# A change to a kernel

A Trainium2 kernel in Tile. Each change is traced through the code before it is run; then its result is given, and at the end why.

## The inputs

From the reference program:

~~~python
D_MODEL = 2048
BATCH = 1
SEQ = 512
DEPTH = 1
H_A = 8
DQK_A = 128
DV_A = 256
D_A = H_A * DV_A
QK_A = H_A * DQK_A
CHUNK = 64
CONV_K = 4
H_B = 16
D_NOPE = 128
D_ROPE = 64
D_HQK = D_NOPE + D_ROPE
D_VB = 128
D_B = H_B * D_VB
Q_LORA = 512
KV_LORA = 512
Q_BLOCK = 128
ROPE_THETA = 10000.0
EPS = 1e-6
NEG_INF = -1e30
SPLIT_SIZES = (QK_A, QK_A, D_A, D_A, H_A, H_A, D_A, Q_LORA, KV_LORA, D_ROPE, D_B, D_MODEL, D_MODEL)
N_IN = sum(SPLIT_SIZES)
kernel_name = "hybrid_mlstm_mla_gated_block"
_drawn_inputs = setup_inputs
def setup_inputs(seed: int = 0) -> dict:
    key = jax.random.key(seed)
    ks = jax.random.split(key, 16)
    f32 = jnp.float32
    def nrm(k, shape, scale):
        return jax.random.normal(k, shape, f32) * scale
    x = nrm(ks[0], (BATCH, SEQ, D_MODEL), 1.0)
    positions = (jax.random.randint(ks[1], (BATCH, 1), 0, 1024, dtype=jnp.int32)
                 + jnp.arange(SEQ, dtype=jnp.int32)[None, :])
    norm_g = 1.0 + nrm(ks[2], (DEPTH, D_MODEL), 0.02)
    w_in = nrm(ks[3], (DEPTH, D_MODEL, N_IN), D_MODEL ** -0.5)
    kb1, kb2 = jax.random.split(ks[4])
    gate_bias = jnp.concatenate([nrm(kb1, (DEPTH, H_A), 0.1),
                                 jnp.linspace(3.0, 6.0, H_A, dtype=f32)[None, :] + nrm(kb2, (DEPTH, H_A), 0.1)], axis=-1)
    conv_w = nrm(ks[5], (DEPTH, CONV_K, 2 * QK_A), CONV_K ** -0.5)
    mlstm_norm_g = 1.0 + nrm(ks[6], (DEPTH, D_A), 0.02)
    w_a = nrm(ks[7], (DEPTH, D_A, D_MODEL), D_A ** -0.5)
    q_lat_g = 1.0 + nrm(ks[8], (DEPTH, Q_LORA), 0.02)
    kv_lat_g = 1.0 + nrm(ks[9], (DEPTH, KV_LORA), 0.02)
    w_uq = nrm(ks[10], (DEPTH, Q_LORA, H_B * D_HQK), Q_LORA ** -0.5)
    w_ukv = nrm(ks[11], (DEPTH, KV_LORA, H_B * (D_NOPE + D_VB)), KV_LORA ** -0.5)
    q_norm_g = 1.0 + nrm(ks[12], (DEPTH, D_HQK), 0.02)
    k_norm_g = 1.0 + nrm(ks[13], (DEPTH, D_HQK), 0.02)
    w_b = nrm(ks[14], (DEPTH, D_B, D_MODEL), D_B ** -0.5)
    w_out = nrm(ks[15], (DEPTH, D_MODEL, D_MODEL), D_MODEL ** -0.5)
    return {"x": x, "positions": positions, "norm_g": norm_g, "w_in": w_in, "gate_bias": gate_bias,
            "conv_w": conv_w, "mlstm_norm_g": mlstm_norm_g, "w_a": w_a, "q_lat_g": q_lat_g,
            "kv_lat_g": kv_lat_g, "w_uq": w_uq, "w_ukv": w_ukv, "q_norm_g": q_norm_g,
            "k_norm_g": k_norm_g, "w_b": w_b, "w_out": w_out}
def setup_inputs(seed=0):
    import zlib
    import numpy as np
    out = dict(_drawn_inputs(seed))
    spreads = {}
    factors = {'norm_g': 7.557,
     'mlstm_norm_g': 8.0,
     'q_lat_g': 8.0,
     'kv_lat_g': 8.0,
     'q_norm_g': 8.0,
     'k_norm_g': 8.0}
    for name, (base, spread) in spreads.items():
        noise = np.random.default_rng([zlib.crc32(name.encode()), seed]).standard_normal(out[name].shape)
        drawn = base * np.exp(spread * noise) if base else spread * noise
        out[name] = __import__('jax').numpy.asarray(drawn.astype(out[name].dtype))
    for name, factor in factors.items():
        out[name] = (out[name] * factor).astype(out[name].dtype)
    return out
~~~

## The kernel

This version passes the check below. Parts that the changes do not touch are left out, as marked.

~~~python
import math
from contextlib import ExitStack
from itertools import chain
import numpy as np
import concourse.bass as bass
import concourse.tile as tile
from concourse import mybir
from concourse._compat import with_exitstack
F32 = mybir.dt.float32
F32R = mybir.dt.float32r
BF16 = mybir.dt.bfloat16
I32 = mybir.dt.int32
# ... lines 13 to 15 left out
P = 128
S = 512
T = S // P
D = 2048
KD = D // P
EPS = 1e-6
MASKED = -1e30
H_A, DK_A, DV_A = 8, 128, 256
H_B, DN, DR, DVB = 16, 128, 64, 128
DHQ = DN + DR
LORA = 512
# ... lines 27 to 33 stand in the diff
    ctx: ExitStack,
    tc: tile.TileContext,
    x, positions, norm_g, w_in, gate_bias, conv_w, mlstm_norm_g, w_a,
    q_lat_g, kv_lat_g, w_uq, w_ukv, q_norm_g, k_norm_g, w_b, w_out,
    ident_c, tri_c, mask_c, freq_c,
    out,
):
# ... lines 41 to 62 stand in the diff
        return sp.tile(shape, F32, tag=name, name=nm(name), bufs=bufs)
    def acc():
        return pa.tile([P, 512], F32, tag="acc", name=nm("acc"))
    def aux():
        return pb.tile([P, 512], F32, tag="aux", name=nm("aux"))
    def f32(ap):
        return ap.bitcast(F32)
    def split(dst_hi, dst_lo, src):
        A.copy(dst_hi, src)
        V.tensor_tensor(dst_lo, src, f32(dst_hi), ALU.subtract)
    def split_scaled(dst_hi, dst_lo, src, scale):
        A.activation(dst_hi, src, AF.Copy, scale=scale)
        V.scalar_tensor_tensor(dst_lo, src, scale, f32(dst_hi), ALU.mult, ALU.subtract)
    def mm3(ps, lh, ll, rh, rl, start, stop):
        PE.matmul(ps, lh, rh, start=start, stop=False)
        PE.matmul(ps, lh, rl, start=False, stop=False)
        PE.matmul(ps, ll, rh, start=False, stop=stop)
    def rsqrt(dst, a, n):
        y = small([P, n], "rs_y")
        t = small([P, n], "rs_t")
        G.tensor_tensor(y, a, mhalf[:, :n], ALU.pow)
        G.tensor_tensor(t, a, y, ALU.mult)
        G.tensor_tensor(t, t, y, ALU.mult)
# ... lines 86 to 96 stand in the diff
                    src[k * P:(k + per) * P, col:col + width].rearrange("(r p) c -> p r c", p=P),
                )
                hi = wp.tile([P, per, width], F32R, tag="whi", name=nm("whi"), bufs=NB_W)
                lo = wp.tile([P, per, width], F32R, tag="wlo", name=nm("wlo"), bufs=NB_L)
                split(hi, lo, raw)
            yield hi[:, k % per, :], lo[:, k % per, :]
    later = []
    def run_later():
        if later:
            later.pop(0)()
    def proj_tok(weights, width, lhs, kn, evac):
        ps = [acc() for _ in range(T)]
        for k, (wh, wl) in enumerate(weights):
            lh, ll = lhs(k)
            for t in range(T):
                mm3(ps[t][:, :width], lh[:, t * P:(t + 1) * P], ll[:, t * P:(t + 1) * P], wh, wl,
                    k == 0, k == kn - 1)
            run_later()
            if k < kn - 1:
                yield T * 3 * width
        for t in range(T):
            evac(t, ps[t][:, :width])
        yield T * 3 * width
    def proj_ch(weights, nsub, rhs, kn, evac):
        ps = [acc() for _ in range(nsub)]
        for k, (wh, wl) in enumerate(weights):
            rh, rl = rhs(k)
            for s in range(nsub):
                mm3(ps[s], wh[:, s * P:(s + 1) * P], wl[:, s * P:(s + 1) * P], rh, rl,
                    k == 0, k == kn - 1)
            run_later()
            if k < kn - 1:
                yield nsub * 3 * S
        for s in range(nsub):
            evac(s, ps[s])
        yield nsub * 3 * S
    def drain(gen):
        for _ in gen:
            pass
    def weave(main, filler):
        for want in main:
            while want > 0:
                got = next(filler, None)
# ... lines 140 to 145 stand in the diff
        SP.dma_start(x_in[k], x[0, :, k * P:(k + 1) * P].rearrange("(t p) c -> p t c", p=P))
    load_x(0)
    ident = const([P, P], F32, "ident")
    SP.dma_start(ident, ident_c)
    ng = const([P, KD], F32, "ng")
    SP.dma_start(ng, norm_g.rearrange("o (k p) -> p (o k)", p=P))
    hT = {}
    ssx = const([P, KD, T], F32, "ssx")
    junk = const([P, 512], BF16, "junk")
    def make_h(k):
        xr = x_in.pop(k)
        ps = aux()
        for t in range(T):
            PE.transpose(ps[:, t * P:(t + 1) * P], xr[:, t, :], ident)
        hi = hp.tile([P, S], F32R, tag=f"hh{k}", name=nm("hh"))
        lo = hp.tile([P, S], F32R, tag=f"hl{k}", name=nm("hl"))
        split_scaled(hi, lo, ps, ng[:, k:k + 1])
        hT[k] = (hi, lo)
        for t in range(T):
            A.activation(junk[:, :P], xr[:, t, :], AF.Square, accum_out=ssx[:, k, t:t + 1])
    def get_h(k):
        if k + 2 < KD and k + 2 not in hT:
            load_x(k + 2)
        if k + 1 < KD and k + 1 not in hT:
            make_h(k + 1)
        return hT[k]
# ... lines 172 to 202 stand in the diff
    G.memset(ones, 1.0)
    msx = const([P, T], F32, "msx")
    V.tensor_reduce(msx, ssx.rearrange("p j t -> p t j"), AX.X, ALU.add)
# ... lines 206 to 212 stand in the diff
        for t in range(T):
            dg = tmp(P, "diag")
# ... lines 215 to 222 stand in the diff
    kvlg = const([P, KL], F32, "kvlg")
    gqn = const([P, 1], F32, "gqn")
    gkn = const([P, 1], F32, "gkn")
    gqr = const([P, DR], F32, "gqr")
    gkr = const([P, DR], F32, "gkr")
    gbias = const([P, 16], F32, "gbias")
    freq = const([P, 32], F32, "freq")
    pos_i = const([P, T], I32, "pos_i")
    cw = const([P, KD, 4], F32, "cw")
    mgh = const([P, KD], F32, "mgh")
    small_loads = [
# ... lines 234 to 241 left out
        (tri, tri_c),
        (mask_f, mask_c),
        (gqn, q_norm_g[:, 0:DN].rearrange("o p -> p o")),
# ... lines 245 to 258 stand in the diff
        G.tensor_scalar(ss, ss, 1.0 / LORA, None, ALU.mult)
        ms = small([P, T], "msl")
        G.tensor_scalar(ms, msx, EPS, None, ALU.mult)
        G.tensor_tensor(ms, ms, ss, ALU.add)
        sc = small([P, T], "scl")
        rsqrt(sc, ms, T)
        for t in range(T):
            V.tensor_scalar(c[t // 2][:, t % 2, :], c[t // 2][:, t % 2, :], sc[:, t:t + 1], None, ALU.mult)
        yield ahead
        for k in range(KL):
            ps = aux()
            for t in range(T):
                PE.transpose(ps[:, t * P:(t + 1) * P], c[t // 2][:, t % 2, k * P:(k + 1) * P], ident)
            lt = big([P, 2, S], F32R, "lat")
# ... lines 273 to 281 stand in the diff
    angf, jq, z2, sn = [ropes[0][:, a, :] for a in range(4)]
    cs, j4, qa = [ropes[1][:, a, :] for a in range(3)]
    ang = angf.rearrange("p (t f) -> p t f", t=T)
# ... lines 285 to 287 left out
    V.tensor_scalar(jq, angf, float(np.float32(2.0 / math.pi)), MAGIC, ALU.mult, ALU.add)
    V.tensor_scalar(jq, jq, -MAGIC, None, ALU.add)
    rest = math.pi / 2
    parts = []
    for _ in range(4):
        m, e = math.frexp(rest)
        part = math.floor(m * 64) / 64 * 2.0 ** e
# ... lines 295 to 297 left out
    for part in parts:
# ... lines 299 to 354 left out
    gb_d = [dp.tile([P, 2, S], F32, tag=f"gb{p}", name=f"gb{p}") for p in range(8)]
    ga_d = [dp.tile([P, 2, S], F32, tag=f"ga{p}", name=f"ga{p}") for p in range(8)]
    def pair_proj(p, c):
# ... lines 358 to 367 left out
        kn = big([P, T, 2, DN], F32, "kn")
        vh = big([P, T, 2, DVB], F32R, "vh")
        vl = big([P, T, 2, DVB], F32R, "vl")
# ... lines 371 to 380 left out
        rs = small([P, 2, T, 2], "rs")
# ... lines 382 to 388 left out
        G.tensor_tensor(qro, qr, ub(rqa), ALU.mult)
        G.tensor_tensor(qrt[:, :, :, 0:32], qr[:, :, :, 32:64], ub(rqb[:, :, 0:32]), ALU.mult)
        G.tensor_tensor(qrt[:, :, :, 32:64], qr[:, :, :, 0:32], ub(rqb[:, :, 32:64]), ALU.mult)
        G.tensor_tensor(qro, qro, qrt, ALU.add)
        krs = tmp(512, "krs").rearrange("p (t u f) -> p t u f", t=T, u=2)
        G.tensor_tensor(krs, ub(krope), rs[:, 1].unsqueeze(3).broadcast_to([P, T, 2, DR]), ALU.mult)
        G.tensor_tensor(kn, kn, rs[:, 1].unsqueeze(3).broadcast_to([P, T, 2, DN]), ALU.mult)
        c.update(qn=qn, kn=kn, vh=vh, vl=vl, qro=qro, krs=krs, srq=srq)
# ... lines 397 to 408 stand in the diff
        ps = {}
        for name in ("qro", "krs"):
            ps[name] = aux()
            for t in range(T):
                PE.transpose(ps[name][:, t * P:(t + 1) * P], c[name][:, t].rearrange("p u f -> p (u f)"), ident)
        q = c["qst"] = big([P, 2, S], F32R, "qst")
        hi = c["krh"] = big([P, 2, S], F32R, "krh")
        lo = c["krl"] = big([P, 2, S], F32R, "krl")
# ... lines 417 to 423 left out
        ps = aux()
# ... lines 425 to 437 left out
        ps = aux()
# ... lines 439 to 461 left out
        ps = aux()
# ... lines 463 to 471 left out
    def values(p, c, u):
        pt_a, pt_b = c[u]["pa"], c[u]["pb"]
        po = aux()
        for j in range(T):
# ... lines 476 to 478 left out
            else:
                s0 = 256
                rh, rl = pt_b[:, 0, j - 2, :], pt_b[:, 1, j - 2, :]
# ... lines 482 to 491 stand in the diff
                qnT=transposed(lambda t: c["qn"][:, t, u, :], gqn[:, 0:1], "qnT"),
                knT=transposed(lambda t: c["kn"][:, t, u, :], gkn[:, 0:1], "knT"),
            )
            if u == 0:
                rope_operands(c)
        yield KEYS_AHEAD
        for step in ("S00 S01", "X00 S02", "X01 S03", "X02 S10", "X03 S11", "O0 X10 S12", "X11 S13", "X12", "X13", "O1"):
            for w in step.split():
                u = int(w[1])
                if w[0] == "S":
                    scores(c, u, int(w[2]))
                elif w[0] == "X":
                    probs_t(c, u, int(w[2]))
# ... lines 505 to 533 stand in the diff
    G.memset(f32(pick), 0.0)
    G.tensor_copy(pick[0:8, :], ident[0:8, 0:8])
    G.tensor_copy(pick[32:40, :], ident[32:40, 32:40])
    emm = const([P, T, 8], F32, "emm")
    ab = const([P, T, T, 8], F32, "ab")
    def mlstm_gates():
        gt = small([P, T, 16], "gt", bufs=1)
# ... lines 541 to 545 left out
        A.activation(e, e, AF.Exp, scale=-1.0)
# ... lines 547 to 563 left out
        ps = aux()
# ... lines 565 to 572 left out
        ps = aux()
# ... lines 574 to 578 left out
        ps = aux()
# ... lines 580 to 582 left out
        for t in range(T):
            PE.transpose(ps[:, 64 + 8 * t:72 + 8 * t], mT[:, t * P:(t + 1) * P], ident[:8, :8])
        gs = const([P, T, 8], F32, "gs")
        V.tensor_copy(gs.rearrange("p t h -> p (t h)"), ps[:, 32:64])
        A.activation(emm.rearrange("p t h -> p (t h)"), ps[:, 64:96], AF.Exp, scale=-1.0)
        for j in range(T):
            V.tensor_tensor(ab[:, j, j, :], ip[:, j, :], ps[:, 8 * j:8 * j + 8], ALU.subtract)
            for i in range(j + 1, T):
# ... lines 591 to 636 stand in the diff
            def taps(j0, j1):
                for j in range(j0, j1):
                    V.scalar_tensor_tensor(cv, xp[:, j:j + S], cw[:, k, j:j + 1], cv, ALU.mult, ALU.add)
            def first():
                V.tensor_scalar(cv, xp[:, 3:515], cw[:, k, 3:4], None, ALU.mult)
                taps(0, 1)
            def second():
                taps(1, 3)
                A.activation(th, cv, AF.Tanh, scale=0.5)
            def third():
                V.scalar_tensor_tensor(cv, th, 1.0, cv, ALU.add, ALU.mult)
                A.copy(o[:, 0, :], cv)
            def fourth():
# ... lines 650 to 677 stand in the diff
        PE.matmul(pn, pick[:, h:h + 1].broadcast_to([P, P]), nT, start=True, stop=True)
        wd_a = big([P, 2, S], F32, "wda")
        wd_b = big([P, 2, 256], F32, "wdb")
        pt_a = [big([P, 2, S], F32R, "sta") for _ in range(2)]
        pt_b = big([P, 2, 2, 256], F32R, "stb")
        def dst(j):
# ... lines 684 to 687 left out
        for j in range(T):
            wd, sh, sl = dst(j)
            n = S - j * P
            V.tensor_scalar(wd[:, 0:P], pn[:, j * P:(j + 1) * P], ab[:, j, j, h:h + 1], None, ALU.max)
            for i in range(j, T):
                o = (i - j) * P
                A.activation(wd[:, o:o + P], wd[:, 0:P] if i == j else pn[:, i * P:(i + 1) * P], AF.Exp,
                             bias=ab[:, j, i, h:h + 1], scale=-1.0)
            G.affine_select(wd[:, 0:P], wd[:, 0:P], [[1, P]], ALU.is_ge, 0.0, base=0, channel_multiplier=-1)
            ps = aux()
            jb = slice(j * P, (j + 1) * P)
            i0 = min(j * P, 256)
            mm3(ps[:, i0:], kT[:, 0, jb], kT[:, 1, jb], qT[:, 0, i0:], qT[:, 1, i0:], True, True)
# ... lines 701 to 715 stand in the diff
        V.scalar_tensor_tensor(den, num[:, :, 256], -1.0, num[:, :, 256], ALU.mult, ALU.max)
        V.tensor_tensor(den, den, emm[:, :, h], ALU.max)
        V.reciprocal(den, den)
        ms = small([P, T], "msn")
        V.tensor_tensor(ms, ss, den, ALU.mult)
        V.scalar_tensor_tensor(ms, ms, 1.0 / DV_A, den, ALU.mult, ALU.mult)
        V.tensor_scalar(ms, ms, EPS, None, ALU.add)
# ... lines 723 to 729 stand in the diff
        yield NORM_AHEAD
# ... lines 731 to 749 stand in the diff
        yield from conv_qk(p, OFF_KA, 8, ks)
# ... lines 751 to 795 stand in the diff
        def evac_out(t, ps, nb=nb):
            xo = tmp(nb.stop - nb.start, "xo")
            SP.dma_start(xo, x[0, t * P:(t + 1) * P, nb])
# ... lines 799 to 804 stand in the diff
def _constants():
    theta = np.float32(-math.log(10000.0)) * np.arange(0, DR, 2, dtype=np.float32) / np.float32(DR)
# ... lines 807 to 812 left out
        "freq_c": freq[None, :],
    }
# ... lines 815 to 821 stand in the diff
        if name in _STACKED:
            a = a[0]
        arrays[f"in_{name}"] = a
    arrays.update({f"in_{n}": a for n, a in _constants().items()})
    for name, a in arrays.items():
        args.append(nc.dram_tensor(name, a.shape, mybir.dt.from_np(a.dtype), kind="ExternalInput").ap())
    args.append(nc.dram_tensor("out_0", (1, S, D), F32, kind="ExternalOutput").ap())
# ... lines 829 to 832 left out
~~~

## The check

Each version is built for the chip and then run in the instruction-level simulator with its race detector on. The run must end, and the outputs must be finite and agree with the reference within bounds. A version can fail by a data race, a semaphore race, a deadlock, NaN or inf, wrong values, a read of memory that it has not written, or a refusal by the build. The simulator fills memory that was never written with NaN and refuses most reads of bytes that still belong to an earlier tile. Tile gives a tile its slot at its first write; tiles of one tag take their slots in the order in which the code first writes them, while other ready work may be reordered; a deadlock over slots is found when the kernel is built.

## Change 1, to the kernel above

~~~diff
--- before.py
+++ after.py
@@ -27,7 +27,8 @@
 KL = LORA // P
 OFF_QA, OFF_KA, OFF_VA, OFF_OA, OFF_IF, OFF_ZA = 0, 1024, 2048, 4096, 6144, 6160
 OFF_C, OFF_ZB, OFF_GA, OFF_GB = 8208, 9296, 11344, 13392
-NB_RAW, NB_W, NB_L, NB_BIG, NB_T, NB_ACC, NB_AUX = 4, 3, 2, 24, 5, 5, 3
+NB_RAW, NB_W, NB_L, NB_BIG, NB_HEAD, NB_T, NB_ACC, NB_AUX = 4, 3, 2, 24, 17, 5, 5, 3
+NB_X, NB_RING, NB_HI, NB_LO = 5, 8, 3, 2
 KEYS_AHEAD, ATTN_STEP, MLSTM_STEP, NORM_AHEAD, OUT_AHEAD, RELOAD_STEP, RELOADED = 8000, 8000, 8000, 30000, 10000, 4000, 5
 @with_exitstack
 def hybrid_kernel(
@@ -41,22 +42,28 @@
     nc = tc.nc
     V, A, G, PE, SP = nc.vector, nc.scalar, nc.gpsimd, nc.tensor, nc.sync
     cst = ctx.enter_context(tc.tile_pool(name="cst", bufs=1))
-    hp = ctx.enter_context(tc.tile_pool(name="hp", bufs=1))
-    wp = ctx.enter_context(tc.tile_pool(name="wp", bufs=1))
-    bp = ctx.enter_context(tc.tile_pool(name="bp", bufs=NB_BIG))
+    sp = ctx.enter_context(tc.tile_pool(name="sp", bufs=4))
     tp = ctx.enter_context(tc.tile_pool(name="tp", bufs=NB_T))
-    sp = ctx.enter_context(tc.tile_pool(name="sp", bufs=4))
     pa = ctx.enter_context(tc.tile_pool(name="pa", bufs=NB_ACC, space=bass.MemoryType.PSUM))
     pb = ctx.enter_context(tc.tile_pool(name="pb", bufs=NB_AUX, space=bass.MemoryType.PSUM))
     dp = ctx.enter_context(tc.tile_pool(name="dp", bufs=1, space=bass.MemoryType.DRAM))
+    pools = {}
+    def open_pool(name, side="left"):
+        guard = tc.tile_pool(name=name, bufs=1, side=side, reuse_waits="tile")
+        pools[name] = (guard, guard.__enter__())
+        return pools[name][1]
+    def close_pool(name):
+        pools.pop(name)[0].__exit__(None, None, None)
     uid = [0]
     def nm(s):
         uid[0] += 1
         return f"{s}_{uid[0]}"
     def const(shape, dt, name):
         return cst.tile(shape, dt, tag=name, name=name)
+    big_pool = [None]
     def big(shape, dt, name):
-        return bp.tile(shape, dt, tag="big", name=nm(name))
+        p, n = big_pool[0]
+        return p.tile(shape, dt, tag="big", name=nm(name), bufs=n)
     def tmp(n, name, dt=F32):
         return tp.tile([P, 516], dt, tag="tmp", name=nm(name))[:, :n]
     def small(shape, name, bufs=None):
@@ -86,11 +93,14 @@
         G.tensor_scalar(t, t, -0.5, 1.5, ALU.mult, ALU.add)
         G.tensor_tensor(dst, t, y, ALU.mult)
     loads = [None]
-    def load_w(src, col, width, kn):
+    wpool = [None]
+    def load_w(src, col, width, kn, first=0):
         per = max(1, 512 // width)
         hi = lo = None
-        for k in range(kn):
+        for i in range(kn):
+            k = (i + first) % kn
             if k % per == 0:
+                wp = wpool[0]
                 raw = wp.tile([P, per, width], F32, tag="raw", name=nm("raw"), bufs=NB_RAW)
                 loads[0] = SP.dma_start(
                     raw,
@@ -140,6 +150,10 @@
                 if got is None:
                     break
                 want -= got
+    sap = open_pool("sap")
+    h8p = open_pool("h8p", "right")
+    hp = open_pool("hp", "right")
+    wpool[0] = open_pool("wpc", "right")
     x_in = {}
     def load_x(k):
         x_in[k] = tmp(512, "xr").rearrange("p (t c) -> p t c", t=T)
@@ -172,31 +186,35 @@
     load_x(1)
     make_h(0)
     wg_raw = const([P, KD, 16], F32, "wg_raw")
-    cq = [big([P, 2, 512], F32, "cq") for _ in range(2)]
-    ckv = [big([P, 2, 512], F32, "ckv") for _ in range(2)]
+    cq_d = [dp.tile([P, 2, 512], F32, tag=f"cq{i}", name=f"cq{i}") for i in range(2)]
+    ckv_d = [dp.tile([P, 2, 512], F32, tag=f"ckv{i}", name=f"ckv{i}") for i in range(2)]
     misc = const([P, T, 80], F32, "misc")
     def evac_c(g):
         def evac(t, ps):
-            q, kv = cq[t // 2][:, t % 2, :], ckv[t // 2][:, t % 2, :]
+            q, kv = cq_d[t // 2][:, t % 2, :], ckv_d[t // 2][:, t % 2, :]
+            cc = tmp(368, "cc")
+            A.copy(cc, ps)
             if g == 0:
-                A.copy(q[:, 0:368], ps)
+                SP.dma_start(q[:, 0:368], cc)
             elif g == 1:
-                A.copy(q[:, 368:512], ps[:, 0:144])
-                V.tensor_copy(kv[:, 0:224], ps[:, 144:368])
+                SP.dma_start(q[:, 368:512], cc[:, 0:144])
+                SP.dma_start(kv[:, 0:224], cc[:, 144:368])
             else:
-                A.copy(kv[:, 224:512], ps[:, 0:288])
+                SP.dma_start(kv[:, 224:512], cc[:, 0:288])
                 V.tensor_copy(misc[:, t, :], ps[:, 288:368])
         return evac
-    def load_c2():
+    def load_c(col, gates):
+        wp, n = wpool[0], 352 if gates else 368
         for k in range(KD):
-            raw = wp.tile([P, 352], F32, tag="raw", name=nm("raw"), bufs=NB_RAW)
-            SP.dma_start(raw, w_in[k * P:(k + 1) * P, OFF_C + 736:OFF_C + 1088])
-            hi = wp.tile([P, 368], F32R, tag="whi", name=nm("whi"), bufs=NB_W)
-            lo = wp.tile([P, 368], F32R, tag="wlo", name=nm("wlo"), bufs=NB_L)
-            split(hi[:, :352], lo[:, :352], raw)
-            split(hi[:, 352:368], lo[:, 352:368], wg_raw[:, k, :])
-            yield hi, lo
-    drain(proj_tok(load_w(w_in, OFF_C, 368, KD), 368, get_h, KD, evac_c(0)))
+            raw = wp.tile([P, 384], F32, tag="raw", name=nm("raw"), bufs=NB_RAW)
+            loads[0] = SP.dma_start(raw[:, :n], w_in[k * P:(k + 1) * P, col:col + n])
+            hi = wp.tile([P, 384], F32R, tag="whi", name=nm("whi"), bufs=NB_W)
+            lo = wp.tile([P, 384], F32R, tag="wlo", name=nm("wlo"), bufs=NB_L)
+            split(hi[:, :n], lo[:, :n], raw[:, :n])
+            if gates:
+                split(hi[:, 352:368], lo[:, 352:368], wg_raw[:, k, :])
+            yield hi[:, :368], lo[:, :368]
+    drain(proj_tok(load_c(OFF_C, False), 368, get_h, KD, evac_c(0)))
     mhalf = const([P, 32], F32, "mhalf")
     G.memset(mhalf, -0.5)
     ones = const([P, P], F32, "ones")
@@ -206,7 +224,6 @@
     V.tensor_scalar(msx, msx, 1.0 / D, EPS, ALU.mult, ALU.add)
     r = const([P, T], F32, "r")
     rsqrt(r, msx, T)
-    r_half = const([P, T], F32, "r_half")
     rB = const([P, S], F32, "rB")
     def spread_r():
         ps = aux()
@@ -215,8 +232,47 @@
             V.tensor_scalar(dg, ident, r[:, t:t + 1], None, ALU.mult)
             PE.matmul(ps[:, t * P:(t + 1) * P], ones, dg, start=True, stop=True)
         A.copy(rB, ps)
-        V.tensor_scalar(r_half, r, 0.5, None, ALU.mult)
-    later.extend((lambda: None, spread_r))
+    H8 = KD // 2
+    hN, a11, sh, sl = {}, [], [], []
+    htop_d = [dp.tile([P, 2, S], F32, tag=f"ht{k}", name=f"ht{k}") for k in range(H8)]
+    def build(j):
+        f = []
+        def normal(k):
+            f.append(tmp(512, "hn"))
+            V.tensor_tensor(f[-1], f32(hT[k][0]), f32(hT[k][1]), ALU.add)
+            V.tensor_tensor(f[-1], f[-1], rB, ALU.mult)
+        def parts():
+            a = sap.tile([P, 2, 256], F32R, tag=f"a11_{j}", name=nm("a11"))
+            b = tmp(512, "a21", F32R).rearrange("p (a c) -> p a c", a=2)
+            for dst, n in ((a, 0), (b, 256)):
+                split(dst[:, 0, :], dst[:, 1, :], f[0][:, n:n + 256])
+                SP.dma_start(htop_d[j][:, :, n:n + 256], f32(dst))
+            hi = h8p.tile([P, S], F32R, tag=f"h8h{j}", name=nm("h8h"))
+            lo = h8p.tile([P, S], F32R, tag=f"h8l{j}", name=nm("h8l"))
+            split(hi, lo, f[1])
+            a11.append(a)
+            hN[H8 + j] = (hi, lo)
+        sums = []
+        def combine():
+            a, b = tmp(512, "s12"), tmp(512, "s34")
+            s1, s2, s3, s4 = a[:, 0:256], a[:, 256:512], b[:, 0:256], b[:, 256:512]
+            V.tensor_tensor(s1, f[0][:, 256:512], f[1][:, 256:512], ALU.add)
+            V.tensor_tensor(s2, s1, f[0][:, 0:256], ALU.subtract)
+            V.tensor_tensor(s3, f[0][:, 0:256], f[0][:, 256:512], ALU.subtract)
+            V.tensor_tensor(s4, f[1][:, 0:256], s2, ALU.subtract)
+            sums.extend((a, b))
+        def split_sums():
+            hi = sap.tile([P, 4, 256], F32R, tag=f"sh{j}", name=nm("sh"))
+            lo = sap.tile([P, 4, 256], F32R, tag=f"sl{j}", name=nm("sl"))
+            for n, src in enumerate(sums):
+                src = src.rearrange("p (a c) -> p a c", a=2)
+                split(hi[:, 2 * n:2 * n + 2, :], lo[:, 2 * n:2 * n + 2, :], src)
+            sh.append(hi)
+            sl.append(lo)
+        return lambda: normal(j), lambda: normal(H8 + j), parts, combine, split_sums
+    later.extend((lambda: None, lambda: None, lambda: None, spread_r))
+    for j in range(H8):
+        later.extend(build(j))
     mask_f = const([P, P], F32, "mask_f")
     tri = const([P, P], F32, "tri")
     qlg = const([P, KL], F32, "qlg")
@@ -245,14 +301,17 @@
         (gkn, k_norm_g[:, 0:DN].rearrange("o p -> p o")),
         (mgh, mlstm_norm_g.rearrange("o (k p) -> p (o k)", p=P)),
     ] + [(cw[:, :, j], conv_w[0, j, :].rearrange("(k p) -> p k", p=P)) for j in range(4)]
-    for _ in proj_tok(load_w(w_in, OFF_C + 368, 368, KD), 368, get_h, KD, evac_c(1)):
+    for _ in proj_tok(load_c(OFF_C + 368, False), 368, get_h, KD, evac_c(1)):
         with tc.issue_after(loads[0].ins):
             for _ in range(2):
                 if small_loads:
                     SP.dma_start(*small_loads.pop(0))
     G.tensor_scalar(mgh, mgh, 0.5, None, ALU.mult)
     latT = [[], []]
-    def latent(i, c, gain, ahead):
+    def latent(i, src, gain, ahead):
+        c = [big([P, 2, 512], F32, "c") for _ in range(2)]
+        for n in range(2):
+            SP.dma_start(c[n], src[n])
         ss = small([P, T], "ssl")
         for t in range(T):
             A.activation(junk, c[t // 2][:, t % 2, :], AF.Square, accum_out=ss[:, t:t + 1])
@@ -273,9 +332,162 @@
             split_scaled(lt[:, 0, :], lt[:, 1, :], ps, gain[:, k:k + 1])
             latT[i].append((lt[:, 0, :], lt[:, 1, :]))
             yield 2000
-    group = proj_tok(load_c2(), 368, get_h, KD, evac_c(2))
-    weave(latent(0, cq, qlg, 12000), group)
-    drain(group)
+    drain(proj_tok(load_c(OFF_C + 736, True), 368, get_h, KD, evac_c(2)))
+    close_pool("wpc")
+    close_pool("hp")
+    v_d = [[dp.tile([P, T, 512], F32, tag=f"v{n}{i}", name=f"v{n}{i}") for n in "hl"] for i in range(4)]
+    o_d, z_d, ga_g, gb_g = [
+        [dp.tile([P, T, 512], F32, tag=f"{n}{i}", name=f"{n}{i}") for i in range(4)] for n in ("od", "zd", "gga", "ggb")]
+    def tanh_out(dst):
+        def done(t, src, inner):
+            o = src if inner else tmp(512, "ot")
+            A.activation(o, src, AF.Tanh, scale=0.5)
+            SP.dma_start(dst[:, t, :], o)
+        return done
+    def silu_out(dst):
+        def done(t, src, inner):
+            o = tmp(512, "ot")
+            A.activation(o, src, AF.Tanh, scale=0.5)
+            V.scalar_tensor_tensor(o, o, 1.0, src, ALU.add, ALU.mult)
+            SP.dma_start(dst[:, t, :], o)
+        return done
+    def split_out(dst):
+        def done(t, src, inner):
+            hi, lo = tmp(512, "oh", F32R), tmp(512, "ol", F32R)
+            split(hi, lo, src)
+            SP.dma_start(dst[0][:, t, :], f32(hi))
+            SP.dma_start(dst[1][:, t, :], f32(lo))
+        return done
+    def strassen(jobs, comb):
+        st = strp[0]
+        def load(src, row, col, tag, bufs):
+            raw = st.tile([P, 2, 512], F32, tag=tag, name=nm(tag), bufs=bufs)
+            SP.dma_start(raw, src[row:row + 256, col:col + 512].rearrange("(r p) c -> p r c", p=P))
+            return raw
+        half = H8 * P
+        def prep(c, p, j):
+            src, col = c["src"], c["col"]
+            x, ring = c["x"], c["ring"]
+            row = j * 256
+            def minus(dst, a, b):
+                V.tensor_tensor(dst, a, b, ALU.subtract)
+            if p == 0:
+                x[j] = load(src, row, col, "rx", NB_X)
+            elif p == 1:
+                ring[0, j] = load(src, row, col + 512, "rr", NB_RING)
+                minus(x[j], ring[0, j], x[j])
+            elif p == 2:
+                ring[1, j] = load(src, half + row, col + 512, "rr", NB_RING)
+                minus(x[j], ring[1, j], x[j])
+            elif p == 4:
+                minus(ring[1, j], ring[1, j], ring[0, j])
+            elif p == 5:
+                ring[2, j] = load(src, half + row, col, "rr", NB_RING)
+            elif p == 6:
+                minus(x[j], x[j], ring[2, j])
+        def part(c, p, j):
+            w = c["ring"][1 if p in (3, 4) else 2, j] if p in (3, 4, 5) else c["x"][j]
+            hi = st.tile([P, 2, 512], F32R, tag="sthi", name=nm("wh"), bufs=NB_HI)
+            lo = st.tile([P, 2, 512], F32R, tag="stlo", name=nm("wl"), bufs=NB_LO)
+            split(hi, lo, w)
+            c["w"] = c.get("w", []) + [(hi, lo)]
+        def mult(c, p, j):
+            ps = c["ps"]
+            if j == 0:
+                if p == 0:
+                    ps["a"] = [acc(), acc()]
+                elif p == 1:
+                    ps["c"] = [acc(), acc()]
+                elif p in (2, 6):
+                    ps["b"] = [aux(), aux()]
+                elif p == 4:
+                    ps["d"] = [acc(), aux()]
+            out = ps["acbcdab"[p]]
+            hi, lo = c["w"].pop(0)
+            for n in range(2):
+                k = 2 * j + n
+                lh, ll = comb(p, k)
+                for i in range(2):
+                    tok = slice(i * P, (i + 1) * P)
+                    first = k == 0 and p not in (3, 5)
+                    cont = p in (3, 5)
+                    PE.matmul(out[i], lh[:, tok], hi[:, n, :], start=first, stop=False, skip_group_check=cont)
+                    PE.matmul(out[i], lh[:, tok], lo[:, n, :], start=False, stop=False, skip_group_check=cont)
+                    PE.matmul(out[i], ll[:, tok], hi[:, n, :], start=False, stop=k == H8 - 1, skip_group_check=cont)
+        def finish(c, p):
+            ps, outs = c["ps"], c["outs"]
+            def keep(name, src):
+                c[name] = st.tile([P, 2, 512], F32, tag=name, name=nm(name))
+                later.extend(lambda i=i: A.copy(c[name][:, i, :], src[i]) for i in range(2))
+            def summed(i, t, n, a, b, op):
+                o = tmp(512, "co")
+                V.tensor_tensor(o, a, b, op)
+                outs[n](t, o, True)
+            if p == 0:
+                keep("s1", ps["a"])
+            elif p == 1:
+                keep("s5", ps["c"])
+            elif p in (2, 4):
+                u, src = c["s1"], ps["b" if p == 2 else "d"]
+                later.extend(lambda i=i: V.tensor_tensor(u[:, i, :], src[i], u[:, i, :], ALU.add) for i in range(2))
+                if p == 4:
+                    later.extend(lambda i=i: summed(i, 2 + i, 1, c["s5"][:, i, :], u[:, i, :], ALU.add) for i in range(2))
+            elif p == 3:
+                later.extend(lambda i=i: summed(i, i, 1, ps["c"][i], c["s1"][:, i, :], ALU.add) for i in range(2))
+            elif p == 5:
+                later.extend(lambda i=i: outs[0](i, ps["a"][i], False) for i in range(2))
+            else:
+                later.extend(lambda i=i: summed(i, 2 + i, 0, c["s1"][:, i, :], ps["b"][i], ALU.subtract) for i in range(2))
+        steps = []
+        for src, col, outs in jobs:
+            c = dict(src=src, col=col, outs=outs, x={}, ring={}, ps={})
+            steps += [(c, p, j) for p in range(7) for j in range(H8 // 2)]
+        prep(*steps[0])
+        prep(*steps[1])
+        part(*steps[0])
+        for n, s in enumerate(steps):
+            if n + 2 < len(steps):
+                prep(*steps[n + 2])
+            if n + 1 < len(steps):
+                part(*steps[n + 1])
+            mult(*s)
+            run_later()
+            if s[2] == H8 // 2 - 1:
+                finish(s[0], s[1])
+            yield 12 * 512
+    def comb_h(p, k):
+        while len(a11 if p == 0 else sh) <= k:
+            run_later()
+        if p == 0:
+            return a11[k][:, 0, :], a11[k][:, 1, :]
+        if p in (5, 6):
+            n = slice((p - 5) * 256, (p - 4) * 256)
+            return tuple(x[:, n] for x in hN[H8 + k])
+        n = {1: 0, 2: 1, 3: 3, 4: 2}[p]
+        return sh[k][:, n, :], sl[k][:, n, :]
+    strp = [open_pool("str", "right")]
+    jobs = []
+    for off, dst, kind in ((OFF_OA, o_d, tanh_out), (OFF_ZA, z_d, silu_out), (OFF_GA, ga_g, tanh_out),
+                           (OFF_GB, gb_g, tanh_out), (OFF_VA, v_d, split_out)):
+        for i in range(2):
+            jobs.append((w_in, off + 1024 * i, [kind(dst[2 * i]), kind(dst[2 * i + 1])]))
+    drain(strassen(jobs, comb_h))
+    while later:
+        run_later()
+    close_pool("str")
+    close_pool("sap")
+    wpool[0] = open_pool("wp")
+    bp = open_pool("bp")
+    big_pool[0] = (bp, NB_BIG)
+    htp = open_pool("htp", "right")
+    for k in range(H8):
+        ht = htp.tile([P, 2, S], F32R, tag=f"ht{k}", name=nm("ht"))
+        SP.dma_start(f32(ht), htop_d[k])
+        hN[k] = (ht[:, 0, :], ht[:, 1, :])
+    def load_h(col):
+        return load_w(w_in, col, 256, KD, first=H8)
+    def get_n(k):
+        return hN[(k + H8) % KD]
     pos_f = const([P, T], F32, "pos_f")
     V.tensor_copy(pos_f, pos_i)
     ropes = [tmp(512, "rope").rearrange("p (a n) -> p a n", a=4) for _ in range(2)]
@@ -397,12 +609,10 @@
     def pair_gate(p, c):
         gz = c["gz"] = big([P, 2, S], F32, "gz")
         def evac(s, ps):
-            zz = tmp(512, "zz")
-            V.tensor_tensor(zz, ps, rB, ALU.mult)
             th = tmp(512, "th")
-            A.activation(th, zz, AF.Tanh, scale=0.5)
-            V.scalar_tensor_tensor(gz[:, s, :], th, 1.0, zz, ALU.add, ALU.mult)
-        yield from proj_ch(load_w(w_in, OFF_ZB + p * 256, 256, KD), 2, get_h, KD, evac)
+            A.activation(th, ps, AF.Tanh, scale=0.5)
+            V.scalar_tensor_tensor(gz[:, s, :], th, 1.0, ps, ALU.add, ALU.mult)
+        yield from proj_ch(load_h(OFF_ZB + p * 256), 2, get_n, KD, evac)
     def halves(u):
         return slice(u * 64, u * 64 + 64), slice(64 - u * 64, 128 - u * 64)
     def rope_operands(c):
@@ -482,10 +692,7 @@
             mm3(po[:, s0:], c["vh"][:, j, u, :], c["vl"][:, j, u, :], rh, rl, j == 0, j == T - 1)
         go = tmp(512, "go")
         V.tensor_tensor(go, po, c["gz"][:, u, :], ALU.mult)
-        if p == 7:
-            split(gB_last[0][:, u, :], gB_last[1][:, u, :], go)
-        else:
-            SP.dma_start(gb_d[p][:, u, :], go)
+        SP.dma_start(gb_d[p][:, u, :], go)
     def pair_attn(p, c):
         for u in range(2):
             c[u] = dict(
@@ -505,29 +712,6 @@
                 else:
                     values(p, c, u)
             yield ATTN_STEP
-    def reload(src, pairs, dst):
-        for p in pairs:
-            hi = big([P, 2, S], F32R, "ghi")
-            lo = big([P, 2, S], F32R, "glo")
-            for s in range(2):
-                raw = wp.tile([P, S], F32, tag="raw", name=nm("raw"), bufs=NB_RAW)
-                SP.dma_start(raw, src[p][:, s, :])
-                split(hi[:, s, :], lo[:, s, :], raw)
-                dst.append((hi[:, s, :], lo[:, s, :]))
-                yield RELOAD_STEP
-    def last_pair():
-        return [big([P, 2, S], F32R, "glast") for _ in range(2)]
-    def both(pair):
-        return [(pair[0][:, s, :], pair[1][:, s, :]) for s in range(2)]
-    def gate_tanh(col, th):
-        def evac(s, ps):
-            V.tensor_tensor(th[s], ps, rB, ALU.mult)
-            A.activation(th[s], th[s], AF.Tanh, scale=0.5)
-        yield from proj_ch(load_w(w_in, col, 256, KD), 2, get_h, KD, evac)
-    u_t = []
-    def gate_b(d):
-        u_t.append(big([P, 2, S], F32, "u"))
-        yield from gate_tanh(OFF_GB + d * 256, [u_t[d][:, s, :] for s in range(2)])
     nT = const([P, S], F32R, "nT")
     G.memset(f32(nT), 0.0)
     pick = const([P, 8], F32R, "pick")
@@ -591,46 +775,26 @@
                 V.tensor_tensor(ab[:, j, i, :], ab[:, j, i - 1, :], gs[:, i - 1, :], ALU.add)
     cs = [dict() for _ in range(8)]
     first = pair_gate(0, cs[0])
-    weave(latent(1, ckv, kvlg, 24000), first)
+    weave(chain(latent(0, cq_d, qlg, 12000), latent(1, ckv_d, kvlg, 12000)), first)
     drain(first)
     drain(pair_proj(0, cs[0]))
     second = pair_gate(1, cs[1])
     weave(mlstm_gates(), second)
     drain(second)
-    gB, gB_last = [], []
     for p in range(8):
-        if p < 7:
-            filler = chain(pair_proj(p + 1, cs[p + 1]), pair_gate(p + 2, cs[p + 2]) if p < 6 else gate_b(0))
-        else:
-            filler = gate_b(1)
-            gB_last.extend(last_pair())
+        filler = chain(*(f for n, f in ((p + 1, pair_proj), (p + 2, pair_gate)) if n < 8 for f in [f(n, cs[n])]))
         weave(pair_attn(p, cs[p]), filler)
         drain(filler)
         cs[p] = None
-    fillb = gate_b(2)
-    weave(reload(gb_d, range(0, RELOADED), gB), fillb)
-    drain(fillb)
-    def lazily(g, src, last):
-        rest = reload(src, range(len(g) // 2, 7), g)
-        def get(k):
-            while k >= len(g):
-                if next(rest, None) is None:
-                    g.extend(both(last))
-            return g[k]
-        return get
-    get_gb = lazily(gB, gb_d, gB_last)
-    for d in range(8):
-        if d >= len(u_t):
-            drain(gate_b(d))
-        def evac_b(s, ps, u=u_t[d]):
-            V.scalar_tensor_tensor(u[:, s, :], u[:, s, :], 1.0, ps, ALU.add, ALU.mult)
-        drain(proj_ch(load_w(w_b, d * 256, 256, KD), 2, get_gb, KD, evac_b))
+    close_pool("bp")
+    bp = open_pool("bph")
+    big_pool[0] = (bp, NB_HEAD)
     def conv_qk(p, base, blk, res):
         def evac(s, ps):
             k = blk + 2 * p + s
             xp = tmp(516, "xp")
             G.memset(xp[:, 0:3], 0.0)
-            V.tensor_tensor(xp[:, 3:515], ps, rB, ALU.mult)
+            A.copy(xp[:, 3:515], ps)
             o = big([P, 2, S], F32R, "qkT")
             cv = tmp(512, "cv")
             th = tmp(512, "th")
@@ -650,28 +814,21 @@
                 V.tensor_tensor(o[:, 1, :], cv, f32(o[:, 0, :]), ALU.subtract)
             later.extend((first, second, third, fourth))
             res.append(o)
-        yield from proj_ch(load_w(w_in, base + p * 256, 256, KD), 2, get_h, KD, evac)
-    def head_v(h, c):
-        vh = big([P, T, 258], F32R, "vh")
-        vl = big([P, T, 258], F32R, "vl")
+        yield from proj_ch(load_h(base + p * 256), 2, get_n, KD, evac)
+    def head_load(h, c):
+        cols = slice((h % 2) * 256, (h % 2 + 1) * 256)
+        vh = c["vh"] = big([P, T, 288], F32R, "vh")
+        vl = c["vl"] = big([P, T, 288], F32R, "vl")
         G.memset(f32(vh[:, :, 256:257]), 1.0)
         G.memset(f32(vh[:, :, 257:258]), 0.0)
         G.memset(f32(vl[:, :, 256:258]), 0.0)
-        def evac_v(t, ps):
-            split_scaled(vh[:, t, 0:256], vl[:, t, 0:256], ps, r[:, t:t + 1])
-        c.update(vh=vh, vl=vl)
-        yield from proj_tok(load_w(w_in, OFF_VA + h * 256, 256, KD), 256, get_h, KD, evac_v)
-    def head_gate(h, c):
+        SP.dma_start(f32(vh[:, :, 0:256]), v_d[h // 2][0][:, :, cols])
+        SP.dma_start(f32(vl[:, :, 0:256]), v_d[h // 2][1][:, :, cols])
+        to = big([P, T, 256], F32, "to")
         og = c["og"] = big([P, T, 256], F32, "og")
-        def evac_o(t, ps):
-            A.activation(og[:, t, :], ps, AF.Tanh, scale=r_half[:, t:t + 1])
-        yield from proj_tok(load_w(w_in, OFF_OA + h * 256, 256, KD), 256, get_h, KD, evac_o)
-        def evac_z(t, ps):
-            tz = tmp(256, "tz")
-            A.activation(tz, ps, AF.Tanh, scale=r_half[:, t:t + 1])
-            V.scalar_tensor_tensor(tz, tz, 1.0, ps, ALU.add, ALU.mult)
-            V.scalar_tensor_tensor(og[:, t, :], og[:, t, :], 1.0, tz, ALU.add, ALU.mult)
-        yield from proj_tok(load_w(w_in, OFF_ZA + h * 256, 256, KD), 256, get_h, KD, evac_z)
+        SP.dma_start(to, o_d[h // 2][:, :, cols])
+        SP.dma_start(og, z_d[h // 2][:, :, cols])
+        V.scalar_tensor_tensor(og, to, 1.0, og, ALU.add, ALU.mult)
     def head_mlstm(h, c):
         qT, kT, vh, vl = (c[n] for n in ("qT", "kT", "vh", "vl"))
         pn = aux()
@@ -701,15 +858,15 @@
             V.scalar_tensor_tensor(wd, ps[:, j * P:], 0.25 * DK_A ** -0.5, wd, ALU.mult, ALU.mult)
             split(sh, sl, wd)
             yield MLSTM_STEP
-        num = big([P, T, 258], F32, "num")
+        num = big([P, T, 288], F32, "num")
         ss = small([P, T], "ssn")
         for i in range(T):
             ps = aux()
             for j in range(i + 1):
                 _, sh, sl = dst(j)
                 o = slice((i - j) * P, (i - j + 1) * P)
-                mm3(ps[:, :258], sh[:, o], sl[:, o], vh[:, j, :], vl[:, j, :], j == 0, j == i)
-            A.copy(num[:, i, :], ps[:, :258])
+                mm3(ps[:, :258], sh[:, o], sl[:, o], vh[:, j, 0:258], vl[:, j, 0:258], j == 0, j == i)
+            A.copy(num[:, i, 0:258], ps[:, :258])
             A.activation(junk[:, :256], ps[:, :256], AF.Square, accum_out=ss[:, i:i + 1])
             yield MLSTM_STEP
         den = small([P, T], "den")
@@ -723,7 +880,6 @@
         rs = small([P, T], "rsn")
         rsqrt(rs, ms, T)
         G.tensor_tensor(rs, rs, den, ALU.mult)
-        G.tensor_tensor(rs, rs, r, ALU.mult)
         c.update(num=num, rs=rs)
     def head_out(h, c):
         num, rs, og = (c[n] for n in ("num", "rs", "og"))
@@ -731,19 +887,13 @@
         for t in range(T):
             V.scalar_tensor_tensor(og[:, t, :], num[:, t, 0:256], rs[:, t:t + 1], og[:, t, :], ALU.mult, ALU.mult)
         yield OUT_AHEAD
-        if h == H_A - 1:
-            hi, lo = gA_last
         for s in range(2):
             ps = aux()
             for t in range(T):
                 PE.transpose(ps[:, t * P:(t + 1) * P], og[:, t, s * P:(s + 1) * P], ident)
-            gain = mgh[:, 2 * h + s:2 * h + s + 1]
-            if h == H_A - 1:
-                split_scaled(hi[:, s, :], lo[:, s, :], ps, gain)
-            else:
-                go = tmp(512, "go")
-                A.activation(go, ps, AF.Copy, scale=gain)
-                SP.dma_start(ga_d[h][:, s, :], go)
+            go = tmp(512, "go")
+            A.activation(go, ps, AF.Copy, scale=mgh[:, 2 * h + s:2 * h + s + 1])
+            SP.dma_start(ga_d[h][:, s, :], go)
     def pair_qk(p):
         qs, ks = [], []
         yield from conv_qk(p, OFF_QA, 0, qs)
@@ -751,45 +901,81 @@
         for u in range(2):
             hs[2 * p + u].update(qT=qs[u], kT=ks[u])
     hs = [dict() for _ in range(H_A)]
-    drain(chain(pair_qk(0), head_v(0, hs[0])))
-    tha = {}
-    def gate_a(d):
-        tha[d] = [tmp(512, "gth") for _ in range(2)]
-        yield from gate_tanh(OFF_GA + d * 256, tha[d])
-    gA, gA_last = [], []
-    for h in range(H_A):
-        filler = head_gate(h, hs[h])
-        weave(head_mlstm(h, hs[h]), filler)
+    drain(pair_qk(0))
+    while later:
+        run_later()
+    head_load(0, hs[0])
+    def reload(src, pool, dst):
+        for p in range(8):
+            for s in range(2):
+                g = pool.tile([P, 2, S], F32R, tag="g", name=nm("g"), bufs=16)
+                raw = wpool[0].tile([P, S], F32, tag="raw", name=nm("raw"), bufs=NB_RAW)
+                SP.dma_start(raw, src[p][:, s, :])
+                split(g[:, 0, :], g[:, 1, :], raw)
+                dst.append((g[:, 0, :], g[:, 1, :]))
+                yield RELOAD_STEP
+    def lazily(g, rest):
+        def get(k):
+            while k >= len(g):
+                next(rest)
+            return g[k]
+        return get
+    u_t = []
+    def out_b(d):
+        u = up.tile([P, T, 512], F32, tag=f"u{d}", name=f"u{d}")
+        SP.dma_start(u, gb_g[d])
+        u_t.append(u)
+        def evac(t, ps):
+            V.scalar_tensor_tensor(u[:, t, :], u[:, t, :], 1.0, ps, ALU.add, ALU.mult)
+        yield from proj_tok(load_w(w_b, d * 512, 512, KD), 512, get_gb, KD, evac)
+    for p in range(4):
+        a, b = 2 * p, 2 * p + 1
+        if p < 3:
+            filler = pair_qk(p + 1)
+        else:
+            close_pool("htp")
+            close_pool("h8p")
+            gp = open_pool("gp", "right")
+            up = open_pool("up", "right")
+            gB = []
+            get_gb = lazily(gB, reload(gb_d, gp, gB))
+            filler = out_b(0)
+        head_load(b, hs[b])
+        weave(head_mlstm(a, hs[a]), filler)
+        weave(head_out(a, hs[a]), filler)
+        if p < 3:
+            head_load(b + 1, hs[b + 1])
+        weave(head_mlstm(b, hs[b]), filler)
+        weave(head_out(b, hs[b]), filler)
         drain(filler)
-        if h == H_A - 1:
-            filler = gate_a(0)
-            gA_last.extend(last_pair())
-        elif h % 2:
-            filler = chain(pair_qk((h + 1) // 2), head_v(h + 1, hs[h + 1]))
-        else:
-            filler = head_v(h + 1, hs[h + 1])
-        weave(head_out(h, hs[h]), filler)
-        drain(filler)
-        hs[h] = None
-    filla = gate_a(1)
-    weave(reload(ga_d, range(0, RELOADED), gA), filla)
-    drain(filla)
-    get_ga = lazily(gA, ga_d, gA_last)
-    for d in range(8):
-        if d not in tha:
-            drain(gate_a(d))
-        th, u = tha.pop(d), u_t[d]
-        def evac_a(s, ps, th=th, u=u):
-            V.scalar_tensor_tensor(th[s], th[s], 1.0, ps, ALU.add, ALU.mult)
-            V.tensor_tensor(u[:, s, :], u[:, s, :], th[s], ALU.add)
-        drain(proj_ch(load_w(w_a, d * 256, 256, KD), 2, get_ga, KD, evac_a))
+        while later:
+            run_later()
+        hs[a] = hs[b] = None
+    close_pool("bph")
+    g2p = open_pool("g2p")
+    for d in range(1, 4):
+        drain(out_b(d))
+    gA = []
+    get_ga = lazily(gA, reload(ga_d, g2p, gA))
     yT = {}
+    def transpose_y(k):
+        ps = aux()
+        for t in range(T):
+            PE.transpose(ps[:, t * P:(t + 1) * P], u_t[k // 4][:, t, (k % 4) * P:(k % 4 + 1) * P], ident)
+        y = gp.tile([P, 2, S], F32R, tag="g", name=nm("y"), bufs=16)
+        split(y[:, 0, :], y[:, 1, :], ps)
+        yT[k] = (y[:, 0, :], y[:, 1, :])
+    for d in range(4):
+        th = g2p.tile([P, T, 512], F32, tag="gate", name=nm("gate"), bufs=1)
+        SP.dma_start(th, ga_g[d])
+        def evac_a(t, ps, th=th, u=u_t[d]):
+            V.scalar_tensor_tensor(th[:, t, :], th[:, t, :], 1.0, ps, ALU.add, ALU.mult)
+            V.tensor_tensor(u[:, t, :], u[:, t, :], th[:, t, :], ALU.add)
+        drain(proj_tok(load_w(w_a, d * 512, 512, KD), 512, get_ga, KD, evac_a))
+        later.extend(lambda k=k: transpose_y(k) for k in range(4 * d, 4 * d + 4))
     def get_y(k):
-        if k not in yT:
-            hi = hp.tile([P, S], F32R, tag=f"hh{k}", name=nm("yh"))
-            lo = hp.tile([P, S], F32R, tag=f"hl{k}", name=nm("yl"))
-            split(hi, lo, u_t[k // 2][:, k % 2, :])
-            yT[k] = (hi, lo)
+        while k not in yT:
+            run_later()
         return yT[k]
     for c0, width in ((0, 512), (512, 512), (1024, 512), (1536, 256), (1792, 256)):
         nb = slice(c0, c0 + width)
@@ -799,6 +985,8 @@
             V.scalar_tensor_tensor(xo, ps, 0.25, xo, ALU.mult, ALU.add)
             SP.dma_start(out[0, t * P:(t + 1) * P, nb], xo)
         drain(proj_tok(load_w(w_out, c0, width, KD), width, get_y, KD, evac_out))
+    for name in ("g2p", "wp", "up", "gp"):
+        close_pool(name)
 _INS = ["x", "positions", "norm_g", "w_in", "gate_bias", "conv_w", "mlstm_norm_g", "w_a",
         "q_lat_g", "kv_lat_g", "w_uq", "w_ukv", "q_norm_g", "k_norm_g", "w_b", "w_out"]
 _STACKED = {"w_in", "w_a", "w_uq", "w_ukv", "w_b", "w_out"}
@@ -815,7 +1003,7 @@
 def kernel(**inputs):
     import concourse.bacc as _bacc
     from concourse.bass_utils import run_bass_kernel_spmd as _run
-    nc = _bacc.Bacc("TRN2", target_bir_lowering=False, num_devices=1)
+    nc = _bacc.Bacc("TRN2", target_bir_lowering=False, num_devices=1, dynamic_dma_scratch_size=1024)
     arrays, args = {}, []
     for name in _INS:
         a = np.ascontiguousarray(inputs[name])
~~~

### Trace

1. The hunks, in order.
 - Constants: adds `NB_HEAD = 17`, `NB_X, NB_RING, NB_HI, NB_LO = 5, 8, 3, 2`.
 - Pools: `hp`, `wp` and `bp` become opened and closed regions with `side` and `reuse_waits="tile"`. `big` uses `big_pool`, and `load_w` gains `first`.
 - Start: `sap` goes left; `h8p`, `hp` and `wpc` go right.
 - `cq`/`ckv` move to DRAM through tmp `cc`, and `load_c` replaces `load_c2`.
 - `build(j)` closures go on `later`. They read `hT` and write `a11`, `sh`, `sl`, `h8h`, `h8l` and `htop_d`.
 - `latent` reloads from DRAM. `wpc` and `hp` close, and `strassen` runs ten jobs from `str`.
 - `sap` and `str` close; `wp`, `bp` and `htp` open. `pair_gate` and `conv_qk` use normalised `hN`.
 - `head_load` replaces `head_v`/`head_gate`. vh/vl/num widen to 288 columns.
 - The output stage runs from `gp`, `up` and `g2p`. DMA scratch is set to 1024.

2. Is the seven-product algebra right? Tokens 0:256 and 256:512 give the rows, and the halves of K give the columns. `s1 = A21+A22`, `s2 = s1-A11`, `s3 = A11-A21`, `s4 = A12-s2`. Weight side: p0 B11; p1 B12-B11 = T1; p2 B22-T1 = T2; p3 B22; p4 B22-B12; p5 B21; p6 T2-B21. The map `{1: 0, 2: 1, 3: 3, 4: 2}` picks s1, s2, s4, s3. Outputs: C11 = P(A11B11)+P(A12B21) in bank pair a. C12 = c (p1 plus p3) + U2. C22 = s5 + U3. C21 = U3 - p6. All four are the Winograd identities.

3. PSUM groups. `"acbcdab"`: a takes 2 acc, c 2 acc, b 2 aux, d 1 acc and 1 aux, so acc peaks at 5 and aux at 2. p3 and p5 continue c and a with `start=False`. The Trainium skill's PSUM page says a matmul without `first_mm` adds where the bit is set and that reads by other engines leave the bits alone, so copying a and c after p0 and p1, whose last matmuls have `stop=True`, does not disturb the sums that p5 and p3 add to. The `s5` copies are queued at the end of p1 and popped in p2's four steps, before p3 adds to c. In `summed`, at most one tensor input is PSUM.

4. Weight slots. The 4 live `rx` tiles plus the next job's first fill 5. `rr`: ring 0 and ring 1 fill 8, and ring 2 tile j finds a free slot because ring 0 tile j is last read by `minus(ring[1, j], ring[1, j], ring[0, j])` at p4. prep p4 precedes prep p5, so no cycle forms there.

5. tmp slots, 5 of them. Build holds f0, f1, then s12 and s34: four. `split_out` holds co, oh, ol: three. In conv, xp0, xp1, cv0 and th0 are live, and cv1 is first written only after `fourth` of s=0. It fits.

6. big in the head phase, 17 slots. With head b running: its vh, vl, og 3, its q/k 2, the next pair's q/k 4, the next head's 3 and the five wd/st tiles make 17. When num comes, wda and wdb are free, giving 3+2+4+3+3+1 = 16. Head a first: 3+3+4+5 = 15. No shortage.

7. Does the queue `later` empty before `close_pool("hp")`? Entries: three `lambda: None`, `spread_r`, then 5 for each of 8 j, so 4 + 40 = 44. They are queued after the first projection. `proj_tok` calls `run_later()` once per k, so 16 for `OFF_C + 368` and 16 for `OFF_C + 736`: 32 pops. Entries 5 to 32 are 28 build closures: j = 0..4 whole (25), then for j = 5 both `normal`s and `parts`. Twelve remain: combine5, split5, and all five closures of j = 6 and of j = 7. No drain stands between the third `proj_tok` and the two closes.

8. What do those twelve read? `normal(6)`, `normal(14)`, `normal(7)` and `normal(15)` run `V.tensor_tensor(f[-1], f32(hT[k][0]), f32(hT[k][1]), ALU.add)`. `hT[k]` was allocated in `hp`. `close_pool("hp")` runs first, then `open_pool("str", "right")` takes the same side.

9. When do they run? Strassen steps 0 to 2 (p0) pop combine5, split5, `normal(6)`. Step 3 needs `a11[6]` and `a11[7]`, so `comb_h` pops through `parts` of j = 7. By step 2 the code has already written rx for j = 0..3, rr for j = 0, and all three `sthi` and both `stlo` slots, with a fourth `sthi` write.

10. Do the regions meet? `hp` is 32 tiles × 2048 = 65536 B. `str` is 5×4096 + 8×4096 + 3×4096 + 2×4096 + 2×4096 = 81920 B, starting from the same edge under `h8p`. It covers all of `hp`, and space cannot be found elsewhere: sap 81920, h8p 32768 and str 81920 make 196608 B, plus tmp 10400 B. Adding hp's 65536 B exceeds 229376 B. The old `hT[6]`, `hT[7]`, `hT[14]`, `hT[15]` bytes therefore belong to `str` tiles when read in program order.

11. Could deferred releases save this? A release that depends on all accessors could hold a `str` tile back until the late `normal`s have read. That needs accesses traced after the pool's exit to count for a closed pool, and nothing printed states it. The `str` and `sap` closes are preceded by `while later: run_later()`; this close is not. The doubt stays open and leaves some chance of passing.

12. Remaining places. `load_h` starts at k = 8 with per = 2, and `get_n` uses `(k + H8) % KD`: consistent. `htop_d` holds hi and lo for both token halves. r drops out of `rs` because z is now normalised. `y` tiles reuse 16 `g` slots after `out_b(3)` has read them. Pools close in stack order on each side. Constants in omitted lines prevent forming the full space total.

13. Weighing. Algebra, PSUM and slot counts hold. The one substantial fault is the read of four `hT` pairs after `hp` is closed and `str` opened over it. It follows from fixed counts (44 queued, 32 popped) on any schedule. The forecast is a failure as an access to bytes that now belong to another tile, with a refusal by the build as the neighbouring form, unless late accessors still hold the closed pool's tiles.

Verdict before the run: it reads memory that it has not written, or goes out of bounds (chance of passing: 42 in 100).

### Result

The version passed the check.

## Why change 1 passed

A near version was refused by the build:

~~~text
ValueError: only gpsimd can initiate dmas that cast (dtypes that differ, or float32r to float32r), but attempted to cast in_=AP(tensor=Tile(name='a11_155_839', shape=VecI64([128, 2, 256]), dtype=dt.float32r, base_partition=0, manual_sbuf_range=None, manual_base_name=None, donated_from=None), offset=0, ap=[[512, 128], [256, 2], [1, 256]], const_val=None, runtime_checks=(), dep_tracking_offset=None) to out=AP(tensor=Tile(name='ht0_656', shape=VecI64([128, 2, 512]), dtype=dt.float32r, base_partition=0, manual_sbuf_range=None, manual_base_name=None, donated_from=None), offset=0, ap=[[1024, 128], [512, 2], [1, 256]], const_val=None, runtime_checks=(), dep_tracking_offset=None)
[cut]
~~~

From that version to this one (the hunks that bear on the fault; one other is left out):

~~~diff
--- before.py
+++ after.py
@@ -235,5 +235,5 @@
     H8 = KD // 2
     hN, a11, sh, sl = {}, [], [], []
-    htop_d = [dp.tile([P, 2, S], F32R, tag=f"ht{k}", name=f"ht{k}") for k in range(H8)]
+    htop_d = [dp.tile([P, 2, S], F32, tag=f"ht{k}", name=f"ht{k}") for k in range(H8)]
     def build(j):
         f = []
@@ -247,5 +247,5 @@
             for dst, n in ((a, 0), (b, 256)):
                 split(dst[:, 0, :], dst[:, 1, :], f[0][:, n:n + 256])
-                SP.dma_start(htop_d[j][:, :, n:n + 256], dst)
+                SP.dma_start(htop_d[j][:, :, n:n + 256], f32(dst))
             hi = h8p.tile([P, S], F32R, tag=f"h8h{j}", name=nm("h8h"))
             lo = h8p.tile([P, S], F32R, tag=f"h8l{j}", name=nm("h8l"))
@@ -336,5 +336,5 @@
     close_pool("wpc")
     close_pool("hp")
-    v_d = [[dp.tile([P, T, 512], F32R, tag=f"v{n}{i}", name=f"v{n}{i}") for n in "hl"] for i in range(4)]
+    v_d = [[dp.tile([P, T, 512], F32, tag=f"v{n}{i}", name=f"v{n}{i}") for n in "hl"] for i in range(4)]
     o_d, z_d, ga_g, gb_g = [
         [dp.tile([P, T, 512], F32, tag=f"{n}{i}", name=f"{n}{i}") for i in range(4)] for n in ("od", "zd", "gga", "ggb")]
@@ -356,6 +356,6 @@
             hi, lo = tmp(512, "oh", F32R), tmp(512, "ol", F32R)
             split(hi, lo, src)
-            SP.dma_start(dst[0][:, t, :], hi)
-            SP.dma_start(dst[1][:, t, :], lo)
+            SP.dma_start(dst[0][:, t, :], f32(hi))
+            SP.dma_start(dst[1][:, t, :], f32(lo))
         return done
     def strassen(jobs, comb):
@@ -457,4 +457,6 @@
             yield 12 * 512
     def comb_h(p, k):
+        while len(a11 if p == 0 else sh) <= k:
+            run_later()
         if p == 0:
             return a11[k][:, 0, :], a11[k][:, 1, :]
@@ -481,5 +483,5 @@
     for k in range(H8):
         ht = htp.tile([P, 2, S], F32R, tag=f"ht{k}", name=nm("ht"))
-        SP.dma_start(ht, htop_d[k])
+        SP.dma_start(f32(ht), htop_d[k])
         hN[k] = (ht[:, 0, :], ht[:, 1, :])
     def load_h(col):
@@ -821,6 +823,6 @@
         G.memset(f32(vh[:, :, 257:258]), 0.0)
         G.memset(f32(vl[:, :, 256:258]), 0.0)
-        SP.dma_start(vh[:, :, 0:256], v_d[h // 2][0][:, :, cols])
-        SP.dma_start(vl[:, :, 0:256], v_d[h // 2][1][:, :, cols])
+        SP.dma_start(f32(vh[:, :, 0:256]), v_d[h // 2][0][:, :, cols])
+        SP.dma_start(f32(vl[:, :, 0:256]), v_d[h // 2][1][:, :, cols])
         to = big([P, T, 256], F32, "to")
         og = c["og"] = big([P, T, 256], F32, "og")
~~~

The easiest break is operand type on the new spills. The Trainium skill's DMA page says a DMA that casts must be issued from GpSimd, and that a float32r source is read as float32, so a float32r destination always casts. The message states the same: "or float32r to float32r". The near version sent `a11` to a float32r `htop_d` with `SP.dma_start(htop_d[j][:, :, n:n + 256], dst)` and was refused. Here `htop_d` and `v_d` are `F32`, and `f32(dst)`, `f32(hi)`, `f32(lo)`, `f32(ht)` and `f32(vh[:, :, 0:256])` make both sides float32. The bytes, already rounded by `split`, move unchanged.

The second risk is the build queue: 44 entries, 32 popped before strassen. Multiplication step 3 asks for `a11[6]` while six entries exist; `while len(a11 if p == 0 else sh) <= k:` supplies it. Without that loop the list index would fail (not run).

Four of the twelve late closures, the `normal`s of j = 6 and j = 7, read `hT` after `close_pool("hp")`. The pass shows these reads are legal. Likely the tile release depends on every traced accessor, and under `reuse_waits="tile"` the overlapping `str` tiles still wait for it. The late `normal` closures need nothing from `str`, so no cycle follows.

On a chip. No chip run of this version is shown, and a pass in the simulator leaves that open.

The trace in hindsight. The last sentence of step 10 and the fault in step 13 went wrong. The counts in step 7 (44, 32, twelve left), the reads and their order in steps 8 and 9, and the byte sums in step 10 stand, but step 10 concluded that the bytes "belong to `str` tiles when read in program order". That assumed a tile's life ends at `close_pool`, though Tile makes a release from all accessors of a tile and schedules only when the context exits. The printed `reuse_waits="tile"` pointed to per-tile waits. Step 11 named this way out and left it open, yet step 13 said that the fault follows "on any schedule" and forecast a failure from it.

Step 9 saw that `comb_h` pops the missing closures but did not credit the loop with preventing an index past the end of `a11`.

No step checked dtypes on the added `SP.dma_start` calls. Step 12 looked at `htop_d` only for its halves. `SP.dma_start(htop_d[j][:, :, n:n + 256], f32(dst))`, with `htop_d` declared `F32`, would have closed the risk that the near version met.

To carry over. When a change spills float32r tiles through DRAM from the sync queue, check that both operands of every such DMA are viewed as float32. When a pool is closed with deferred work still reading it, ask whether the release follows the last traced accessor before calling the read stale.
